# A change to a kernel

A Trainium2 kernel in raw Bass. Each change is traced through the code before it is run; then its result is given, and at the end why.

## The inputs

From the reference program:

~~~python
D_MODEL = 1024
BATCH = 1
SEQ = 512
DEPTH = 2
HEAD_DIM = 64
ROT_DIM = HEAD_DIM // 4
ROPE_THETA = 500000.0
NORM_EPS = 1e-6
Q_BLOCK = 128
D_FF = 2816
SB_HEADS = 4
NSA_HEADS = 8
NSA_GROUPS = 2
NSA_HPG = NSA_HEADS // NSA_GROUPS
NSA_CMP_LEN = 32
NSA_CMP_STRIDE = 16
NSA_CMP_HIDDEN = 2 * HEAD_DIM
NSA_SEL_LEN = 64
NSA_SEL_N = 16
NSA_WINDOW = 512
NSA_FORCED_SCORE = 1.0e4
DSA_HEADS = 4
DSA_IDX_HEADS = 8
DSA_IDX_DIM = 32
DSA_IDX_ROT = DSA_IDX_DIM // 4
DSA_TOPK = 256
SB_W = SB_HEADS * HEAD_DIM
NSA_QW = NSA_HEADS * HEAD_DIM
NSA_KVW = NSA_GROUPS * HEAD_DIM
DSA_QW = DSA_HEADS * HEAD_DIM
IN_WIDTHS = (SB_W, SB_W, SB_W,
             NSA_QW, NSA_KVW, NSA_KVW, NSA_KVW, NSA_KVW, NSA_KVW, NSA_KVW, 3 * NSA_HEADS,
             DSA_QW, HEAD_DIM, HEAD_DIM, DSA_IDX_HEADS * DSA_IDX_DIM, DSA_IDX_DIM, DSA_IDX_HEADS)
D_IN = sum(IN_WIDTHS)
DEPTH_2 = 1
HEADS_PER_GROUP = 8
DILATED_GROUPS = ((128, 1), (512, 4), (2048, 16))
N_GROUPS = len(DILATED_GROUPS)
def setup_inputs(seed=0):
    out = dict(first_inputs(seed))
    for name, value in second_inputs(seed + 1).items():
        if name != "x":
            out[name + "_2"] = value
    return out
def setup_inputs(seed=0):
    import zlib
    import numpy as np
    out = dict(_drawn_inputs(seed))
    spreads = {}
    factors = {'ffn1_norm': 2.922,
     'nsa_q_norm': 8.0,
     'nsa_k_norm': 8.0,
     'dsa_q_norm': 8.0,
     'dsa_k_norm': 8.0,
     'ffn2_norm': 4.012,
     'b_glu_2': 24.033,
     'b_conv_ln_2': 24.805,
     'rel_bias_table_2': 8.0,
     'g_pre_mix_2': 8.0,
     'b_dw_2': 31.689,
     'g_conv_ln_2': 8.0,
     'b_conv_out_2': 37.349,
     'g_post_mix_2': 8.0,
     'g_pre_ffn_2': 7.27,
     'g_post_ffn_2': 8.0}
    for name, (base, spread) in spreads.items():
        noise = np.random.default_rng([zlib.crc32(name.encode()), seed]).standard_normal(out[name].shape)
        drawn = base * np.exp(spread * noise) if base else spread * noise
        out[name] = jnp.asarray(drawn.astype(out[name].dtype))
    for name, factor in factors.items():
        out[name] = (out[name] * factor).astype(out[name].dtype)
    return out
~~~

## The kernel

This version passes the check below. Parts that the changes do not touch are left out, as marked.

~~~python
import math
from contextlib import ExitStack
import numpy as np
import concourse.bass as bass
from concourse import mybir
P = 128
F32 = mybir.dt.float32
F32R = mybir.dt.float32r
ALU = mybir.AluOpType
ACT = mybir.ActivationFunctionType
AX = mybir.AxisListType
D, S, L = 1024, 512, 2
KD = D // P
TB = S // P
# ... lines 15 to 19 left out
UNIT = 8 * P
SLOTS = 4
AHEAD = 3
FFN_UNITS = 2 * FT + KD * 3
HD, G, SB_H = 64, 2, 4
# ... lines 25 to 30 left out
CU = S + CW - 1
# ... lines 32 to 44 left out
def program(nc, A, out, layers=L, dumps=()):
# ... lines 46 to 49 left out
    h_hi = fixed.tensor("h_hi", KD * S, F32R)
    h_lo = fixed.tensor("h_lo", KD * S, F32R)
    raw = [fixed.tensor(f"unit_raw{s}", UNIT) for s in range(SLOTS)]
    w_hi_at = fixed.at
    w_hi = [fixed.tensor(f"unit_hi{s}", UNIT, F32R) for s in range(SLOTS)]
    w_lo = [fixed.tensor(f"unit_lo{s}", UNIT, F32R) for s in range(SLOTS)]
    cst = fixed.tensor("constants", A["constants"].shape[1])
    gains = fixed.tensor("gains", A["gains"].shape[1])
    tiny = fixed.tensor("norm_small", 8)
    eps_col = fixed.tensor("eps_col", 2)
    val = [fixed.tensor(f"val{i}", S) for i in range(2)]
    sq = [fixed.tensor(f"sq{i}", S) for i in range(2)]
    ssq = fixed.tensor("ssq", S)
# ... lines 63 to 65 left out
    inv_d = inv_d_sq[:, 0:1]
# ... lines 67 to 79 left out
    m_lo = part3.tensor("m_lo", KD * S, F32R)
# ... lines 81 to 94 left out
    zsq = val[0]
    kcn, hss, hstd, hrs = ssq[:, 0:P], ssq[:, P:P + 32], ssq[:, P + 32:P + 64], ssq[:, P + 64:P + 72]
# ... lines 97 to 101 left out
    relu, neg_s = val, sq
    index_s, picked, mask_k = ssq, val[0], val[1]
# ... lines 104 to 132 left out
    def rstd_col(b):
        return tiny[:, 4 + b:5 + b]
# ... lines 135 to 144 left out
    m_lo2 = merge.tensor("m_lo2", KD * S, F32R)
    ya = nc.alloc_sbuf_tensor_at("ya", [P, KD * S], F32, offset=merge.at)
    m_hi2 = merge.tensor("m_hi2", KD * S, F32R)
# ... lines 148 to 162 left out
    o_bank_cols = slice(256, 256 + HD)
    y_mix = nc.alloc_sbuf_tensor_at("y_mix", [P, KD * S], F32, offset=c_hi_at)
    bias_once = nc.dram_tensor("bias_once", (NG * NH2, BW), F32, kind="Internal").ap()
    bias_dram = nc.dram_tensor("bias_rows", (NG * NH2, P * BW), F32, kind="Internal").ap()
    def bc(name, i):
        return b2[:, B2[name][0] + i:B2[name][0] + i + 1]
    def tile(t, k, n=S):
        return t[:, k * n:(k + 1) * n]
    bank = [nc.alloc_psum_tensor(f"bank{i}", [P, S], F32) for i in range(8)]
    o_bank = bank[5][:, 256:256 + HD]
    sem = nc.alloc_semaphore
    gains_loaded, consts_loaded = sem("gains_loaded"), sem("constants_loaded")
    loaded = [sem(f"x_loaded{i}") for i in range(4)]
    raw_full = [sem(f"raw_full{s}") for s in range(SLOTS)]
# ... lines 177 to 188 stand in the diff
              "silu prod act_hi act_lo x_new sq zeroed ssq_add").split():
        s[n] = sem(n)
    nums = [v.num for v in s.values()]
    assert nums == list(range(nums[0], nums[0] + len(nums)))
    phase_sems = range(nums[0], nums[-1] + 1)
    def fence(e, f):
        e.drain().then_inc(arrived, 1)
        if e is nc.gpsimd:
            e.wait_ge(arrived, 4 * f + 4)
            e.sem_inc(passed, 1)
            e.sem_clear(phase_sems)
            e.drain().then_inc(released, 1)
        e.wait_ge(released, f + 1)
        e.sem_inc(passed, 1)
    def split_hi(act, r, u):
        act.wait_ge(raw_full[u % SLOTS], 16 * (r + u // SLOTS + 1))
        if not isinstance(r, int) or r * SLOTS + u >= SLOTS:
            act.wait_ge(unit_used, SLOTS * r + u - (SLOTS - 1) + 1)
        nc.scalar.activation(w_hi[u % SLOTS][:], raw[u % SLOTS][:], ACT.Copy).then_inc(unit_hi, 1)
    def split_lo(dve, r, u):
        dve.wait_ge(unit_hi, SLOTS * r + u + 1)
        nc.vector.tensor_tensor(w_lo[u % SLOTS][:], raw[u % SLOTS][:], w_hi[u % SLOTS][:].bitcast(F32),
                                ALU.subtract).then_inc(unit_lo, 1)
    def three(out_ap, w_h, w_l, r_h, r_l, first, last):
        nc.tensor.matmul(out_ap, w_h, r_h, start=first, stop=False)
        nc.tensor.matmul(out_ap, w_h, r_l, start=False, stop=False)
        return nc.tensor.matmul(out_ap, w_l, r_h, start=False, stop=last)
    def unit_product(pe, r, u, dst, hi, lo, k0=0, n=8, first=True, last=True, late=None, each=None):
        pe.wait_ge(unit_lo, SLOTS * r + u + 1)
        for k in range(n):
            w = slice(k * P, (k + 1) * P)
            if late is not None and k == n - 1:
                pe.wait_ge(late, n)
            if each is not None:
                pe.wait_ge(each, k + 1)
            mm = three(dst, w_hi[u % SLOTS][:, w], w_lo[u % SLOTS][:, w], tile(hi, k0 + k), tile(lo, k0 + k),
                       first and k == 0, last and k == n - 1)
        mm.then_inc(unit_used, 1)
    def both(e, body, last):
        if last:
            body(0)
            body(1, final=True)
        else:
            with e.Fori(0, 2) as i:
                body(i)
    def sum_pe(pe):
        pe.wait_ge(consts_loaded, 16)
# ... lines 236 to 250 stand in the diff
        dve.wait_ge(s["stat_rs"], use + 1)
        for b in range(TB):
            nc.vector.tensor_scalar(diag[:, b * P:(b + 1) * P], ident, tiny[:, 4 + b:5 + b], None,
                                    ALU.mult).then_inc(s["stat_diag"], 1)
        dve.wait_ge(s["rstd"], use + 1)
    def scaled_hi(act, xk, hk, gain):
        nc.scalar.activation(hk, xk, ACT.Copy, scale=gain).then_inc(s["h_hi"], 1)
    def scaled_lo(dve, xk, hk, lk, gain, no):
        dve.wait_ge(s["h_hi"], no)
# ... lines 260 to 268 stand in the diff
        unit_product(pe, r, 1, bank[2][:], h_hi, h_lo)
        spread_pe(pe, 0)
        gate_up(0, 1)
        with pe.Fori(1, FT // 2) as i:
            for t in range(2):
                pe.wait_ge(s["prod"], 2 * i + t - 1)
                gate_up(i, t)
        rd = r + FT // 2
        with pe.Fori(0, 2) as i:
            for t in range(4):
                pe.wait_ge(s["x_new"], 4 * i + t + 1)
                for j, n in enumerate((8, 8, 6)):
                    pe.wait_ge(s["act_lo"], 2 + min(8 * j + 8, FT))
                    unit_product(pe, rd + 3 * i, 3 * t + j, bank[4 + t % 2][:], act_hi, act_lo, 8 * j, n, j == 0, j == 2)
        if post:
            pe.wait_ge(s["ssq_add"], 2 + KD)
            stats_pe(pe, 1)
    def ffn_act(act, f, r, g=None, last=False):
        fence(act, f)
        stats_act(act, 0, eps_col[:, 0:1])
        with act.Fori(0, FT // 2) as i:
            for t in range(2):
                split_hi(act, r + i, 2 * t + AHEAD)
                act.wait_ge(s["gate"], 2 * i + t + 1)
                nc.scalar.activation(silu[t][:], silu[t][:], ACT.Silu).then_inc(s["silu"], 1)
                split_hi(act, r + i, 2 * t + 1 + AHEAD)
                act.wait_ge(s["prod"], 2 * i + t + 3)
                nc.scalar.activation(act_hi[:, bass.ds(2 * i * S + t * S, S)], val[t][:], ACT.Copy).then_inc(s["act_hi"], 1)
        rd = r + FT // 2
        res = y if last else x
        def down(i, final=False):
            for t in range(4):
                for j in range(3):
                    if not final or 3 * t + j + AHEAD < 12:
                        split_hi(act, rd + 3 * i, 3 * t + j + AHEAD)
                act.wait_ge(s["x_new"], 4 * i + t + 3)
                act.wait_ge(s["ssq_add"], 4 * i + t + 1)
                a = bass.ds(4 * i * S + t * S, S)
                nc.scalar.activation(sq[t % 2][:], res[:, a], ACT.Square).then_inc(s["sq"], 1)
                if not last:
                    scaled_hi(act, x[:, a], h_hi[:, a], gains[:, bass.ds(g + 4 * i + t, 1)])
        both(act, down, last)
        if last:
            stats_act(act, 1, eps_col[:, 0:1])
    def ffn_dve(dve, f, r, g=None, last=False):
        fence(dve, f)
        dve.sem_inc(s["prod"], 2)
# ... lines 316 to 318 left out
        dve.sem_inc(s["x_new"], 2)
        dve.sem_inc(s["act_lo"], 2)
        with dve.Fori(0, FT // 2) as i:
            for t in range(2):
                for gu in range(2):
                    split_lo(dve, r + i, 2 * t + gu + AHEAD)
                    if gu == 0:
                        dve.wait_ge(unit_used, SLOTS * (r + i) + 2 * t + 1 + 1)
                        dve.wait_ge(s["prod"], 2 * i + t + 1)
                        nc.vector.tensor_tensor(silu[t][:], bank[t][:], rs_ffn[:], ALU.mult).then_inc(s["gate"], 1)
                dve.wait_ge(unit_used, SLOTS * (r + i) + 2 * t + 2 + 1)
                dve.wait_ge(s["silu"], 2 * i + t + 1)
                dve.wait_ge(s["act_lo"], 2 * i + t + 1)
                nc.vector.tensor_tensor(val[t][:], silu[t][:], bank[2 + t][:], ALU.mult).then_inc(s["up"], 1)
                dve.wait_ge(s["up"], 2 * i + t + 1)
                nc.vector.tensor_tensor(val[t][:], val[t][:], rs_ffn[:], ALU.mult).then_inc(s["prod"], 1)
                dve.wait_ge(s["act_hi"], 2 * i + t + 1)
                a = bass.ds(2 * i * S + t * S, S)
                nc.vector.tensor_tensor(act_lo[:, a], val[t][:], act_hi[:, a].bitcast(F32),
                                        ALU.subtract).then_inc(s["act_lo"], 1)
        rd = r + FT // 2
        def down(i, final=False):
            for t in range(4):
                for j in range(3):
                    if not final or 3 * t + j + AHEAD < 12:
                        split_lo(dve, rd + 3 * i, 3 * t + j + AHEAD)
                dve.wait_ge(unit_used, SLOTS * (rd + 3 * i) + 3 * t + 3 + 1)
                a = bass.ds(4 * i * S + t * S, S)
                if last:
                    ins = nc.vector.tensor_copy(y[:, a], bank[4 + t % 2][:])
                else:
                    ins = nc.vector.scalar_tensor_tensor(out=x[:, a], in0=bank[4 + t % 2][:], scalar=0.5, in1=x[:, a],
                                                         op0=ALU.mult, op1=ALU.add)
                ins.then_inc(s["x_new"], 1)
                if not last:
                    scaled_lo(dve, x[:, a], h_hi[:, a], h_lo[:, a], gains[:, bass.ds(g + 4 * i + t, 1)], 4 * i + t + 1)
# ... lines 355 to 361 stand in the diff
        nc.gpsimd.memset(ssq[:], 0.0).then_inc(s["ssq_add"], 2)
        sum_squares(pool)
    def sum_squares(pool, use=0):
        for m in range(KD):
            pool.wait_ge(s["sq"], KD * use + m + 1)
            pool.wait_ge(s["ssq_add"], (KD + 2) * use + m + 2)
            nc.gpsimd.tensor_tensor(ssq[:], ssq[:], sq[m % 2][:], ALU.add).then_inc(s["ssq_add"], 1)
    NAT_BANKS = ([6, 7, 0, 1], [2, 3, 4, 5])
    def chunk_banks(c):
        return NAT_BANKS[(c + 1) % 2]
    def natural_unit(pe, r, u, banks, k0, nk, cols, first, last):
        pe.wait_ge(unit_lo, SLOTS * r + u + 1)
        for k in range(nk):
            w = slice(k * cols, (k + 1) * cols)
            for b in range(TB):
                t = slice((k0 + k) * S + b * P, (k0 + k) * S + (b + 1) * P)
                mm = three(bank[banks[b]][:, 0:cols], h_hi[:, t], h_lo[:, t], w_hi[u % SLOTS][:, w],
                           w_lo[u % SLOTS][:, w], first and k == 0, last and k == nk - 1)
        mm.then_inc(unit_used, 1)
# ... lines 381 to 387 left out
    def mix1_pe(pe, f, r):
        unit_product(pe, r, 0, bank[0][:], h_hi, h_lo, each=s["h_lo"])
        fence(pe, f)
        sum_pe(pe)
        for u in range(1, 6):
            unit_product(pe, r, u, bank[u][:], h_hi, h_lo)
            if u == 1:
                spread_pe(pe, 0)
        for u in range(6, 24):
            c = (u - 10) // 4 if u < 22 else 3
            j = (u - 10) % 4 if u < 22 else u - 22
            if j == 0:
                if c == -1:
                    pe.wait_ge(s["x_val"], 4)
                elif c == 0:
                    pe.wait_ge(s["sb_out"], 4)
                elif c == 1:
                    pe.wait_ge(s["v_out"], TB)
                elif c == 2:
# ... lines 407 to 417 left out
        for u in range(24, 32):
            kv, part = (u - 24) // 4, (u - 24) % 4
            pe.wait_ge(unit_lo, SLOTS * r + u + 1)
            pe.sem_inc(passed, 1)
            for i in range(8):
                pos, q = 8 * (part % 2) + i, 2 * kv + part // 2
                w = slice(i * P, (i + 1) * P)
                for xs, ws in ((xc_hi, w_hi), (xc_lo, w_hi), (xc_hi, w_lo)):
                    for g in range(G):
                        half = slice(64 * g, 64 * g + 64)
                        blocks = xs[q][half, :].rearrange("p (c l) -> p c l", l=STRIDE)[:, part // 2:part // 2 + NC, pos]
                        mm = nc.tensor.matmul(bank[[6, 7, 0, 1][2 * kv + g]][0:NC, 0:P], blocks, ws[u % SLOTS][half, w],
                                              start=(part == 0 and i == 0 and xs is xc_hi and ws is w_hi),
                                              stop=(part == 3 and i == 7 and ws is w_lo))
            mm.then_inc(unit_used, 1)
# ... lines 433 to 451 left out
    def mix1_act(act, f, r, l):
        fence(act, f)
        act.dma_start(mc[:], A["mixer_constants"]).then_inc(s["mixer_in"], 16)
        act.dma_start(gn[:], A["mixer_gains"][l]).then_inc(s["mixer_in"], 16)
        stats_act(act, 0, eps_col[:, 0:1])
        ends = {13: 0, 17: 1, 21: 2}
        act.wait_ge(s["mixer_in"], 32)
        for u in range(32):
            def out_t(c, b):
                act.wait_ge(s["turned"], 4 * c + b + 1)
                src = bank[chunk_banks(c)[b]][:, 0:512].rearrange("p (j t) -> p j t", j=4)
                dst = heads_t[:, 4 * c * S:4 * (c + 1) * S].rearrange("p (j t) -> p j t", j=4)[:, :, b * P:(b + 1) * P]
# ... lines 464 to 472 left out
            if u in (1, 2, 3, 4):
# ... lines 474 to 476 left out
                nc.scalar.activation(xc_hi[q][:, 0:S], val[q % 2][:], ACT.Copy).then_inc(s["x_hi"], 1)
            if u == 9:
                act.wait_ge(s["stat_rs"], 1)
                act.wait_ge(unit_used, SLOTS * r + u + 1 + 1)
                for b in range(TB):
                    nc.scalar.activation(v_nat[:, b * 512:(b + 1) * 512], bank[chunk_banks(-1)[b]][:], ACT.Copy, scale=rstd_col(b)).then_inc(s["v_out"], 1)
            if u in ends:
                act.wait_ge(unit_used, SLOTS * r + u + 1 + 1)
# ... lines 485 to 488 left out
            for c in range(3):
                for b, at in enumerate((14, 14, 15, 15)):
                    if u == at + 4 * c:
                        n = norm_heads[c]
                        act.wait_ge(s["head_sum"], 4 * c + b + 1)
                        nc.scalar.activation(hstd[:, b * 8:b * 8 + n], hss[:, b * 8:b * 8 + n], ACT.Sqrt,
                                             bias=eps_col[:, 0:1], scale=1.0 / HD).then_inc(s["head_std"], 1)
            if u == 23:
                act.wait_ge(unit_used, SLOTS * r + u + 1 + 1)
                for b in range(TB):
                    nc.scalar.activation(small[:, b * SMALL:(b + 1) * SMALL], bank[chunk_banks(3)[b]][:, 0:SMALL], ACT.Copy, scale=rstd_col(b)).then_inc(s["small_out"], 1)
            if u in (28, 31):
                kv = 0 if u == 28 else 1
                act.wait_ge(unit_used, SLOTS * r + (28 if kv == 0 else 32) + 1)
# ... lines 503 to 526 left out
    def mix1_dve(dve, f, r):
# ... lines 528 to 536 left out
        def squares(q, z, rows, n):
# ... lines 538 to 543 left out
            nc.vector.tensor_reduce(hss[rows, b * 8:b * 8 + n], zsq[rows, 0:n * HD].rearrange("p (h d) -> p h d", d=HD),
                                    AX.X, ALU.add).then_inc(s["head_sum"], 1)
# ... lines 546 to 566 left out
        for u in range(32):
            if u + AHEAD < 32:
                split_lo(dve, r, u + AHEAD)
            if u in (1, 2, 3, 4):
# ... lines 571 to 578 left out
                dve.wait_ge(unit_used, SLOTS * r + 2 + 1)
                link(nc.vector.tensor_tensor(val[q % 2][:], bank[q // 2][:], rs_full[:], ALU.mult))
                nc.vector.tensor_tensor(val[q % 2][:].rearrange("p (c l) -> p c l", l=STRIDE),
                                        val[q % 2][:].rearrange("p (c l) -> p c l", l=STRIDE),
                                        pe_t(q).unsqueeze(1).to_broadcast([P, S // STRIDE, STRIDE]), ALU.add).then_inc(s["x_val"], 1)
# ... lines 584 to 586 left out
            if 2 <= u < 6:
                dve.wait_ge(unit_used, SLOTS * r + u + 1 + 1)
                nc.vector.scalar_tensor_tensor(out=sb_t[:, (u - 2) * S:(u - 1) * S], in0=bank[u][:], scalar=QS if u < 4 else 1.0,
                                               in1=rs_full[:], op0=ALU.mult, op1=ALU.mult).then_inc(s["sb_out"], 1)
# ... lines 591 to 616 left out
    O_BANK = (4, 5, 4, 5, 7)
# ... lines 618 to 662 left out
    def mix2_pe(pe, f):
# ... lines 664 to 726 left out
        def compressed_values(b, bt):
            pe.wait_ge(s["cmp_pt"], b + 1)
            probs = cmp_t[:].rearrange("p (g q) -> p g q", g=G)
            for i in range(2):
                h = 2 * bt + i
                dst = bank[O_BANK[bt]][:].rearrange("p (g i q) -> p g i q", g=G, i=2)[:, :, i, :]
# ... lines 733 to 781 left out
    def mix2_act(act, f):
        fence(act, f)
        turns = [0]
        def stick(h, slot):
# ... lines 786 to 790 left out
            elif slot == LN_SLOT:
                act.wait_ge(s["sb_e"], h + 1)
                nc.scalar.activation(sb_a[:], sb_a[:], ACT.Ln, bias=one_col).then_inc(s["sb_ln"], 1)
# ... lines 794 to 814 left out
        for hi, v, _ in pairs:
            nc.scalar.activation(hi, v, ACT.Copy).then_inc(s["split_hi"], 1)
        for b in range(TB):
# ... lines 818 to 822 left out
            for j in range(SLOT_COUNT):
                n = JOBS * b + j
                if j < JOBS:
# ... lines 826 to 830 left out
                    nc.scalar.activation(prob[bt % 2][:, c * S:c * S + w], neg_s[n % 2][:, 0:w], ACT.Exp, scale=-1.0,
                                         bias=neg_m[:, m:m + 1], accum_out=den[:, m:m + 1]).then_inc(s["job_exp"], 1)
# ... lines 833 to 850 left out
            for i, (bk, tile0) in enumerate(((4, 2), (5, 4), (7, 6))):
                for g in range(2):
                    rows = slice(64 * g, 64 * g + 64)
                    dst = o_t[rows, tile0 * S:(tile0 + 2) * S].rearrange("p (i t) -> p i t", i=2)[:, :, b * P:(b + 1) * P]
# ... lines 855 to 859 left out
    def mix2_pool(pool, f, l):
        fence(pool, f)
        bias_copies_pool(pool, l)
        for b in range(TB):
            for bt in range(BATCHES):
                pool.wait_ge(s["coef"], BATCHES * b + bt + 1)
                tile3 = prob[bt % 2][:, 3 * S:3 * S + (b + 1) * P]
                nc.gpsimd.tensor_scalar(tile3, tile3, coef[:, place(b, bt, 3):place(b, bt, 4)], None, ALU.mult).then_inc(s["scaled_p"], 1)
    def mix2_dve(dve, f):
# ... lines 869 to 875 left out
        def stick(h, slot):
# ... lines 877 to 887 left out
            if slot == SP_SLOT:
                dve.wait_ge(s["sb_ln"], h + 1)
                nc.vector.scalar_tensor_tensor(out=sb_a[:], in0=sb_z[:], scalar=0.0, in1=sb_a[:], op0=ALU.max,
                                               op1=ALU.add).then_inc(s["sb_sp"], 1)
# ... lines 892 to 896 left out
        def index_sum(b, heads):
            for h in heads:
# ... lines 899 to 903 left out
                nc.vector.scalar_tensor_tensor(out=index_s[:, 0:n], in0=relu[q % 2][:, 0:n], scalar=sm[:, b, GATE + 24 + h:GATE + 25 + h],
                                               in1=prev, op0=ALU.mult, op1=ALU.add).then_inc(s["idx_acc"], 1)
        for i, (hi, v, lo) in enumerate(to_split()):
            dve.wait_ge(s["split_hi"], i + 1)
            nc.vector.tensor_tensor(lo, v, hi.bitcast(F32), ALU.subtract).then_inc(s["split_lo"], 1)
        for b in range(TB):
# ... lines 910 to 915 left out
            for g in range(G):
                last = nc.vector.tensor_tensor(cs[:, 4 * g:4 * g + 4, :], bank[(2, 7)[g]][:, 0:P].rearrange("p (h c) -> p h c", h=4),
# ... lines 918 to 929 left out
            nc.vector.tensor_tensor(cp, cp, cmp_m[:, 8:16].unsqueeze(2).to_broadcast([P, 8, NC]), ALU.mult).then_inc(s["cmp_scaled"], 1)
# ... lines 931 to 963 left out
    def mix3_pe(pe, f, r):
        fence(pe, f)
        with pe.Fori(0, KD) as m:
# ... lines 967 to 971 left out
            pe.wait_ge(unit_lo, SLOTS * (r + m) + 3 + 1)
# ... lines 973 to 976 left out
            mm.then_inc(unit_used, 1)
        pe.wait_ge(s["m_lo"], KD - 1)
        rd = r + KD
        with pe.Fori(0, 2) as i:
            for t in range(4):
                pe.wait_ge(s["x_new"], 4 * i + t + 1)
                unit_product(pe, rd + i, t, bank[6 + t % 2][:], m_hi, m_lo, late=s["m_lo"])
    def mix3_act(act, f, r, gn_col):
# ... lines 985 to 989 left out
        with act.Fori(0, KD) as m:
# ... lines 991 to 996 left out
            nc.scalar.activation(m_hi[:, bass.ds(m * S, S)], val[0][:], ACT.Copy).then_inc(s["m_hi"], 1)
        rd = r + KD
        with act.Fori(0, 2) as i:
            for t in range(4):
                split_hi(act, rd + i, t + AHEAD)
                act.wait_ge(s["x_new"], 4 * i + t + 3)
                act.wait_ge(s["ssq_add"], 4 * i + t + 1)
                a = bass.ds(4 * i * S + t * S, S)
                nc.scalar.activation(sq[t % 2][:], x[:, a], ACT.Square).then_inc(s["sq"], 1)
                scaled_hi(act, x[:, a], h_hi[:, a], gains[:, bass.ds(gn_col + 4 * i + t, 1)])
    def mix3_dve(dve, f, r, gn_col):
        fence(dve, f)
        dve.sem_inc(s["x_new"], 2)
        dve.sem_inc(s["gate_free"], 3)
        dve.sem_inc(s["branches"], 1)
# ... lines 1012 to 1016 left out
        with dve.Fori(0, KD) as m:
            for g in range(4):
                split_lo(dve, r + m, g + AHEAD)
                if g < 3:
                    dve.wait_ge(unit_used, SLOTS * (r + m) + g + 1 + 1)
# ... lines 1022 to 1025 left out
                    dve.sem_inc(s["gate_free"], 1)
            dve.wait_ge(unit_used, SLOTS * (r + m) + 4 + 1)
# ... lines 1028 to 1030 left out
            nc.vector.tensor_tensor(part[2][:], sig[2][:], bank[5][:], ALU.mult).then_inc(s["branches"], 1)
            dve.wait_ge(s["branches"], m + 2)
            nc.vector.tensor_tensor(part[0][:], part[0][:], part[1][:], ALU.add).then_inc(s["part_sum"], 1)
            dve.wait_ge(s["part_sum"], m + 1)
            nc.vector.tensor_tensor(val[0][:], part[0][:], part[2][:], ALU.add).then_inc(s["m_val"], 1)
            dve.wait_ge(s["m_hi"], m + 1)
            a = bass.ds(m * S, S)
            nc.vector.tensor_tensor(m_lo[:, a], val[0][:], m_hi[:, a].bitcast(F32), ALU.subtract).then_inc(s["m_lo"], 1)
        rd = r + KD
        with dve.Fori(0, 2) as i:
            for t in range(4):
                split_lo(dve, rd + i, t + AHEAD)
                dve.wait_ge(unit_used, SLOTS * (rd + i) + t + 1 + 1)
                a = bass.ds(4 * i * S + t * S, S)
                nc.vector.tensor_tensor(x[:, a], x[:, a], bank[6 + t % 2][:], ALU.add).then_inc(s["x_new"], 1)
                scaled_lo(dve, x[:, a], h_hi[:, a], h_lo[:, a], gains[:, bass.ds(gn_col + 4 * i + t, 1)], 4 * i + t + 1)
    def mix3_pool(pool, f):
        fence(pool, f)
        nc.gpsimd.memset(ssq[:], 0.0).then_inc(s["ssq_add"], 2)
# ... lines 1050 to 1070 left out
    def bias_copies_pool(pool, l):
# ... lines 1072 to 1074 left out
        pool.dma_start(bias_dram[bass.ds(n * l, n)].rearrange("h (a w) -> h a w", w=BW), rows).then_inc(bias_stored, 16)
# ... lines 1076 to 1084 left out
    def blk1_pe(pe, f, r):
        pe.wait_ge(s["h_lo"], 2)
# ... lines 1087 to 1153 left out
        for p in range(PAIRS):
            for i in range(6):
# ... lines 1156 to 1159 left out
                pe.wait_ge(unit_lo, SLOTS * r + u + 1)
# ... lines 1161 to 1166 left out
                mm.then_inc(unit_used, 1)
# ... lines 1168 to 1171 left out
    def blk1_act(act, f, r):
# ... lines 1173 to 1175 left out
        for u in range(12):
            split_hi(act, r, u + AHEAD)
            if u >= 8:
                act.wait_ge(unit_used, SLOTS * r + u + 1 + 1)
                for k in (2 * u - 16, 2 * u - 15):
                    act.wait_ge(s["h_f32"], k + 1)
                    nc.scalar.activation(tile(h_hi, k), val[k % 2][:], ACT.Copy).then_inc(s["h_hi"], 1)
            if u % 4 == 3:
                g = u // 4
                act.wait_ge(s["stat_rs"], 1)
                act.wait_ge(unit_used, SLOTS * r + u + 1 + 1)
# ... lines 1187 to 1190 left out
        for u in range(12, 28):
            c, j = divmod(u - 12, 2)
            split_hi(act, r, u + AHEAD)
            if j == 1:
                act.wait_ge(unit_used, SLOTS * r + u + 1 + 1)
                if c >= 2:
                    act.wait_ge(s["glu"], c - 1)
                nc.scalar.activation(sq[c % 2][:], bank[5 + 2 * (c % 2)][:], ACT.Sigmoid, bias=bc("b_gate", c)).then_inc(s["sig"], 1)
# ... lines 1199 to 1215 left out
        for p in range(PAIRS):
            for i in range(6):
# ... lines 1218 to 1221 left out
                act.wait_ge(unit_used, SLOTS * r + u + 1 + 1)
# ... lines 1223 to 1230 left out
    def blk1_dve(dve, f, r):
        fence(dve, f)
        stats_dve(dve, 0)
        nc.vector.tensor_copy(ssq[:], bank[6][:]).then_inc(s["rs_out"], 1)
        dve.wait_ge(s["rs_out"], 1)
        def normalised(k):
            if k >= 2:
                dve.wait_ge(s["h_lo"], k - 1)
            g = 3 * L * KD + k
            nc.vector.scalar_tensor_tensor(out=val[k % 2][:], in0=tile(x, k), scalar=gains[:, g:g + 1], in1=ssq[:],
                                           op0=ALU.mult, op1=ALU.mult).then_inc(s["h_f32"], 1)
        def normalised_lo(k):
            dve.wait_ge(s["h_hi"], k + 1)
            nc.vector.tensor_tensor(tile(h_lo, k), val[k % 2][:], tile(h_hi, k).bitcast(F32), ALU.subtract).then_inc(s["h_lo"], 1)
        taps = [(c, k) for c in range(KD) for k in range(CW)]
        at = [0]
        def convolve(count, tiles):
            while count > 0 and at[0] < len(taps) and taps[at[0]][0] < tiles:
# ... lines 1249 to 1256 left out
                else:
                    dst = val[0][:] if k < CW - 1 else u_conv[:, u0 + CW - 1:u0 + CU]
                    ins = nc.vector.scalar_tensor_tensor(out=dst, in0=u_conv[:, u0 + k:u0 + k + S], scalar=w, in1=val[0][:],
                                                         op0=ALU.mult, op1=ALU.add)
# ... lines 1261 to 1263 left out
        for u in range(12):
            split_lo(dve, r, u + AHEAD)
# ... lines 1266 to 1273 left out
        for u in range(12, 28):
            c, j = divmod(u - 12, 2)
            split_lo(dve, r, u + AHEAD)
            if j == 1:
                dve.wait_ge(unit_used, SLOTS * r + u + 1 + 1)
                dve.wait_ge(s["sig"], c + 1)
                nc.vector.scalar_tensor_tensor(out=u_conv[:, c * CU + CW - 1:(c + 1) * CU], in0=bank[4 + 2 * (c % 2)][:],
                                               scalar=bc("b_value", c), in1=sq[c % 2][:], op0=ALU.add, op1=ALU.mult).then_inc(s["glu"], 1)
            convolve(5, (u - 11) // 2)
        def slot(p, t):
            if 0 <= t - 2 < 8:
# ... lines 1285 to 1289 left out
                nc.vector.tensor_scalar(o2[:, b * 512 + h * HD:b * 512 + (h + 1) * HD], o_bank, rden2[:, n:n + 1], None,
                                        ALU.mult).then_inc(s["o_out"], 1)
            if t < 8:
# ... lines 1293 to 1298 left out
                for g, (c0, w) in enumerate(spans(b)[0]):
                    off = (256, 768, 1280)[g]
                    ins = nc.vector.tensor_tensor_reduce(out=neg_s2[:, c0:c0 + w], in0=bank[2 + g][:, 0:w],
                                                         in1=bias_t[h % 2][:, off - w:off], scale=-1.0, scalar=3e38,
                                                         op0=ALU.add, op1=ALU.min, accum_out=neg_m3[:, g:g + 1])
# ... lines 1304 to 1307 left out
        for p in range(PAIRS):
            for i in range(6):
                u = 28 + 6 * p + i
                split_lo(dve, r, u + AHEAD)
# ... lines 1312 to 1319 left out
    def blk1_pool(pool, f):
        fence(pool, f)
        pool.wait_ge(bias_stored, 16 * L)
# ... lines 1323 to 1330 left out
    def blk2_pe(pe, f, r):
        fence(pe, f)
# ... lines 1333 to 1342 left out
        for u in range(4):
            pe.wait_ge(unit_lo, SLOTS * r + u + 1)
            for i in range(2):
                if 2 * u + i >= 2:
                    pe.wait_ge(s["ya_out"], 2 * u + i - 1)
                for k in range(4):
                    w = slice((4 * i + k) * P, (4 * i + k + 1) * P)
                    mm = three(bank[i][:], w_hi[u][:, w], w_lo[u][:, w], tile(o_hi2, k), tile(o_lo2, k), k == 0, k == 3)
            mm.then_inc(unit_used, 1)
            if u == 2:
                pe.wait_ge(s["ssq_add"], 2 + KD)
                sum_pe(pe)
        spread_pe(pe, 0)
        pe.wait_ge(s["ya_out"], KD)
        with pe.Fori(0, 2) as i:
            for t in range(4):
                pe.wait_ge(s["m_val"], 4 * i + t + 1)
                for j in range(3):
                    hi, lo = (c_hi, c_lo) if j == 2 else (h_hi, h_lo)
                    if j == 2:
# ... lines 1363 to 1374 stand in the diff
            act.wait_ge(s["o_tr"], t + 1)
            nc.scalar.activation(tile(o_hi2, t), bank[t % 2][:], ACT.Copy).then_inc(s["o_hi"], 1)
        def square(k):
            act.wait_ge(s["centred"], k + 1)
            act.wait_ge(s["ssq_add"], k + 1)
            nc.scalar.activation(sq[k % 2][:], u_conv[:, k * CU + CW - 1:(k + 1) * CU], ACT.Square).then_inc(s["sq"], 1)
        def attention_out(u):
            act.wait_ge(unit_used, SLOTS * r + u + 1 + 1)
            for i in range(2):
                nc.scalar.activation(tile(ya, 2 * u + i), bank[i][:], ACT.Copy).then_inc(s["ya_out"], 1)
        split_hi(act, r, AHEAD)
        for u, tiles in enumerate(((0, 1, 2), (3, 4, 5), (6, 7))):
# ... lines 1387 to 1389 left out
            split_hi(act, r, u + 1 + AHEAD)
        stats_act(act, 0, eps_col[:, 1:2])
        for k in range(KD):
            act.wait_ge(s["c_norm"], k + 1)
            nc.scalar.activation(val[k % 2][:], val[k % 2][:], ACT.Silu, bias=bc("b_ln", k)).then_inc(s["c_val"], 1)
            act.wait_ge(s["c_val"], k + 1)
            nc.scalar.activation(tile(c_hi, k), val[k % 2][:], ACT.Copy).then_inc(s["c_hi"], 1)
            if k == 0:
                attention_out(3)
        with act.Fori(0, 2) as i:
            for t in range(4):
                for j in range(3):
                    split_hi(act, r + 1 + 3 * i, 3 * t + j + AHEAD)
                    if j < 2:
                        act.wait_ge(unit_used, SLOTS * (r + 1 + 3 * i) + 3 * t + j + 1 + 1)
                        act.wait_ge(s["branches"], 4 * i + t + 1)
# ... lines 1406 to 1424 stand in the diff
        dve.sem_inc(s["branches"], 1)
        dve.sem_inc(s["x_new"], 2)
        for t in range(4):
            dve.wait_ge(s["o_hi"], t + 1)
            nc.vector.tensor_tensor(tile(o_lo2, t), bank[t % 2][:], tile(o_hi2, t).bitcast(F32), ALU.subtract).then_inc(s["o_lo"], 1)
        dve.wait_ge(s["mean"], 1)
        for k in range(KD):
            uk = u_conv[:, k * CU + CW - 1:(k + 1) * CU]
            nc.vector.tensor_tensor(uk, uk, bank[5][:], ALU.subtract).then_inc(s["centred"], 1)
        for u in range(AHEAD):
            split_lo(dve, r, u + AHEAD)
        stats_dve(dve, 0)
        for k in range(KD + 1):
            if k < KD:
                if k >= 2:
                    dve.wait_ge(s["c_lo"], k - 1)
                nc.vector.scalar_tensor_tensor(out=val[k % 2][:], in0=u_conv[:, k * CU + CW - 1:(k + 1) * CU],
                                               scalar=bc("g_ln", k), in1=bank[6][:], op0=ALU.mult, op1=ALU.mult).then_inc(s["c_norm"], 1)
            if k >= 1:
                dve.wait_ge(s["c_hi"], k)
                nc.vector.tensor_tensor(tile(c_lo, k - 1), val[(k - 1) % 2][:], tile(c_hi, k - 1).bitcast(F32),
                                        ALU.subtract).then_inc(s["c_lo"], 1)
            if k == 0:
                split_lo(dve, r, 2 * AHEAD)
        with dve.Fori(0, 2) as i:
            for t in range(4):
                for j in range(3):
                    split_lo(dve, r + 1 + 3 * i, 3 * t + j + AHEAD)
                dve.wait_ge(unit_used, SLOTS * (r + 1 + 3 * i) + 3 * t + 3 + 1)
                dve.wait_ge(s["sig"], 8 * i + 2 * t + 2)
                a = bass.ds(4 * i * S + t * S, S)
                nc.vector.tensor_tensor(part2_[0][:], sig2[0][:], ya[:, a], ALU.mult)
                nc.vector.scalar_tensor_tensor(out=part2_[1][:], in0=bank[3 * (t % 2) + 2][:], scalar=b2[:, bass.ds(B2["b_conv_out"][0] + 4 * i + t, 1)],
                                               in1=sig2[1][:], op0=ALU.add, op1=ALU.mult).then_inc(s["branches"], 1)
                dve.wait_ge(s["branches"], 4 * i + t + 2)
                nc.vector.tensor_tensor(val[t % 2][:], part2_[0][:], part2_[1][:], ALU.add).then_inc(s["m_val"], 1)
                dve.wait_ge(s["m_hi"], 4 * i + t + 1)
                nc.vector.tensor_tensor(m_lo2[:, a], val[t % 2][:], m_hi2[:, a].bitcast(F32), ALU.subtract).then_inc(s["m_lo"], 1)
        with dve.Fori(0, 2) as i:
            for t in range(4):
                split_lo(dve, r + 7 + i, t + AHEAD)
# ... lines 1466 to 1493 stand in the diff
        @block.sync
        def _(sp):
            sp.dma_start(gains[:], A["gains"]).then_inc(gains_loaded, 16)
            sp.dma_start(x[:, 0:2 * S], A["x"][:, 0:2 * S]).then_inc(loaded[0], 16)
            sp.dma_start(raw[0][:], A["units"][0]).then_inc(raw_full[0], 16)
            for i in range(1, 4):
                sp.dma_start(x[:, 2 * i * S:2 * (i + 1) * S], A["x"][:, 2 * i * S:2 * (i + 1) * S]).then_inc(loaded[i], 16)
            for q in range(1, SLOTS):
                sp.dma_start(raw[q][:], A["units"][q]).then_inc(raw_full[q], 16)
            sp.dma_start(cst[:], A["constants"]).then_inc(consts_loaded, 16)
            with sp.Fori(1, n_units // SLOTS) as r:
                for q in range(SLOTS):
# ... lines 1506 to 1512 stand in the diff
        def _(pe):
            pe.sem_inc(unit_used, 1)
            bias_rows_pe(pe)
            with pe.Fori(0, L) as l:
                r, f = l * PER_LAYER, l * PHASES
                ffn_pe(pe, f, r)
                mix1_pe(pe, f + 1, r + 17)
                mix2_pe(pe, f + 2)
                mix3_pe(pe, f + 3, r + 25)
                ffn_pe(pe, f + 4, r + 35)
            blk1_pe(pe, F2, R2)
            blk2_pe(pe, F2 + 1, R2 + 13)
            ffn_pe(pe, F2 + 2, R2 + 22, post=True)
        @block.scalar
        def _(act):
# ... lines 1528 to 1530 left out
            for m in range(KD):
                act.wait_ge(loaded[m // 2], 16)
                scaled_hi(act, tile(x, m), tile(h_hi, m), gains[:, m:m + 1])
                if m >= 3:
                    act.wait_ge(s["ssq_add"], m - 2)
                nc.scalar.activation(sq[m % 2][:] if m else ssq[:], tile(x, m), ACT.Square).then_inc(s["sq"], 1)
                if m == 1:
                    split_hi(act, 0, 0)
            for u in range(1, AHEAD):
                split_hi(act, 0, u)
            with act.Fori(0, L) as l:
# ... lines 1542 to 1551 left out
        def _(dve):
            nc.vector.memset(eps_col[:, 0:1], EPS)
            nc.vector.memset(eps_col[:, 1:2], LN_EPS)
            dve.wait_ge(gains_loaded, 16)
            for m in range(KD):
                dve.wait_ge(loaded[m // 2], 16)
                scaled_lo(dve, tile(x, m), tile(h_hi, m), tile(h_lo, m), gains[:, m:m + 1], m + 1)
                if m == 1:
                    split_lo(dve, 0, 0)
                if m >= 1:
                    dve.wait_ge(s["sq"], m + 1)
                    if m >= 2:
                        dve.wait_ge(s["ssq_add"], m - 1)
                    nc.vector.tensor_tensor(ssq[:], ssq[:], sq[m % 2][:], ALU.add).then_inc(s["ssq_add"], 1)
            for u in range(1, AHEAD):
                split_lo(dve, 0, u)
            dve.wait_ge(consts_loaded, 16)
            with dve.Fori(0, L) as l:
# ... lines 1570 to 1577 left out
            ffn_dve(dve, F2 + 2, R2 + 22, last=True)
        @block.gpsimd
        def _(pool):
            bias_rows_pool(pool)
            with pool.Fori(0, L) as l:
                f = l * PHASES
                ffn_pool(pool, f)
                fence(pool, f + 1)
                mix2_pool(pool, f + 2, l)
                mix3_pool(pool, f + 3)
                ffn_pool(pool, f + 4)
# ... lines 1589 to 1594 stand in the diff
def whole_units(w):
    return column_tiles(w).reshape(-1, P, UNIT)
def gate_up_units(w):
    return w.reshape(KD, P, 2, FT, P).transpose(3, 2, 1, 0, 4).reshape(2 * FT, P, UNIT)
def down_units(w):
    tiles = column_tiles(w)
    units = np.zeros((KD, 3, P, 8, P), np.float32)
    for j, n in enumerate((8, 8, 6)):
        units[:, j, :, :n] = tiles[:, :, 8 * j:8 * j + n]
    return units.reshape(3 * KD, P, UNIT)
def natural_units(w):
# ... lines 1606 to 1677 left out
def layout(a):
    units = []
    for l in range(L):
# ... lines 1681 to 1683 left out
    gains = [columns(a[n][l]) for l in range(L) for n in ("ffn1_norm", "mix_norm", "ffn2_norm")]
    gains += [columns(a[n][0]) for n in ("g_pre_mix_2", "g_pre_ffn_2")]
# ... lines 1686 to 1691 left out
    return dict(
# ... lines 1693 to 1695 left out
        gains=np.concatenate(gains, 1),
# ... lines 1697 to 1712 left out
~~~

## The check

Each version is built for the chip and then run in the instruction-level simulator with its race detector on. The run must end, and the outputs must be finite and agree with the reference within bounds. A version can fail by a data race, a semaphore race, a deadlock, NaN or inf, wrong values, a read of memory that it has not written, or a refusal by the build. The simulator fills memory that was never written with NaN and refuses most reads of bytes that still belong to an earlier tile.

## Change 1, to the kernel above

~~~diff
--- before.py
+++ after.py
@@ -177,12 +177,12 @@
     unit_hi, unit_lo, unit_used = sem("unit_hi_done"), sem("unit_lo_done"), sem("unit_used")
     arrived, released = sem("arrived"), sem("released")
     passed = sem("passed")
-    stored, x_final = sem("stored"), sem("x_final")
+    stored, x_final, x_final_pool = sem("stored"), sem("x_final"), sem("x_final_pool")
     bias_made, bias_stored = sem("bias_made"), sem("bias_stored")
     bias_in = [sem(f"bias_in{i}") for i in range(2)]
     s = {}
     for n in ("gains_in bias_tab_in bias_mm bias_out_a bias_out_v glu qk_out o_out conv job_parts mean centred c_norm c_val c_hi c_lo ya_out x_post y_norm "
-              "stat_sum stat_std stat_rs stat_diag rstd h_f32 h_hi h_lo "
+              "sq_summed stat_sum stat_std stat_rs stat_diag rstd h_f32 h_hi h_lo "
               "dve_step x_val x_hi x_lo pad sb_out v_out t_out turned roped small_out hid cmp_mm cmp_turned mixer_in zn head_sum head_std gates vcb_zero "
               "job_red job_sc job_exp job_tr job_pv pt_out gate up gate_free rs_out hid_n hid_tr split_hi split_lo coef scaled_a scaled_p cmp_scaled sb_z sb_sp sb_c sb_w sb_o sb_d sb_zm sb_abs sb_e sb_ln idx_mm idx_relu idx_acc "
               "cmp_sc cmp_exp cmp_tr cmp_pt cmp_o cmp_sub merged_o o_hi o_lo o_tr sig branches part_sum m_val m_hi m_lo "
@@ -236,15 +236,21 @@
         for b in range(TB):
             mm = nc.tensor.matmul(bank[7][:, b:b + 1], ssq[:, b * P:(b + 1) * P], inv_d, start=True, stop=True)
         mm.then_inc(s["stat_sum"], 1)
+    def tile_sum_pe(pe, k, no, dst):
+        pe.wait_ge(s["sq"], no)
+        for b in range(TB):
+            mm = nc.tensor.matmul(dst[:, b:b + 1], sq[k % 2][:, b * P:(b + 1) * P], inv_d, start=(k == 0 and b == 0), stop=(k == KD - 1),
+                                  skip_group_check=True)
+        mm.then_inc(s["sq_summed"], 1)
     def spread_pe(pe, use):
         pe.wait_ge(s["stat_diag"], TB * (use + 1))
         nc.tensor.matmul(bank[6][:], ones, diag[:], start=True, stop=True).then_inc(s["rstd"], 1)
     def stats_pe(pe, use):
         sum_pe(pe)
         spread_pe(pe, use)
-    def stats_act(act, use, eps):
+    def stats_act(act, use, eps, sums=None):
         act.wait_ge(s["stat_sum"], use + 1)
-        nc.scalar.activation(tiny[:, 0:TB], bank[7][:, 0:TB], ACT.Sqrt, bias=eps).then_inc(s["stat_std"], 1)
+        nc.scalar.activation(tiny[:, 0:TB], bank[7][:, 0:TB] if sums is None else sums[:, 0:TB], ACT.Sqrt, bias=eps).then_inc(s["stat_std"], 1)
     def stats_dve(dve, use):
         dve.wait_ge(s["stat_std"], use + 1)
         nc.vector.reciprocal(tiny[:, 4:4 + TB], tiny[:, 0:TB]).then_inc(s["stat_rs"], 1)
@@ -260,9 +266,23 @@
         nc.vector.scalar_tensor_tensor(out=lk, in0=xk, scalar=gain, in1=hk.bitcast(F32), op0=ALU.mult,
                                        op1=ALU.subtract).then_inc(s["h_lo"], 1)
     def ffn_pe(pe, f, r, post=False):
-        unit_product(pe, r, 0, bank[0][:], h_hi, h_lo, each=s["h_lo"])
-        fence(pe, f)
-        sum_pe(pe)
+        if post:
+            pe.wait_ge(unit_lo, SLOTS * r + 1)
+            for k in range(KD + 1):
+                if k < KD:
+                    pe.wait_ge(s["h_lo"], k + 1)
+                    w = slice(k * P, (k + 1) * P)
+                    mm = three(bank[0][:], w_hi[0][:, w], w_lo[0][:, w], tile(h_hi, k), tile(h_lo, k), k == 0, k == KD - 1)
+                    if k == KD - 1:
+                        mm.then_inc(unit_used, 1)
+                if k >= 1:
+                    tile_sum_pe(pe, k - 1, 2 * KD + k, bank[7])
+            fence(pe, f)
+            pe.sem_inc(s["stat_sum"], 1)
+        else:
+            unit_product(pe, r, 0, bank[0][:], h_hi, h_lo, each=s["h_lo"])
+            fence(pe, f)
+            sum_pe(pe)
         def gate_up(i, t):
             for gu in range(2):
                 unit_product(pe, r + i, 2 * t + gu, bank[t + 2 * gu][:], h_hi, h_lo)
@@ -355,7 +375,7 @@
         both(dve, down, last)
         if last:
             stats_dve(dve, 1)
-            post_dve(dve, y, "g_post_ffn", x_final)
+            post_dve(dve)
     def ffn_pool(pool, f):
         fence(pool, f)
         pool.wait_ge(s["stat_sum"], 1)
@@ -1363,12 +1383,16 @@
                         pe.wait_ge(s["c_lo"], KD)
                     unit_product(pe, r + 1 + 3 * i, 3 * t + j, bank[3 * (t % 2) + j][:], hi, lo)
         pe.wait_ge(s["m_lo"], KD - 1)
-        with pe.Fori(0, 2) as i:
-            for t in range(4):
-                pe.wait_ge(s["x_new"], 4 * i + t + 1)
-                unit_product(pe, r + 7 + i, t, bank[6 + t % 2][:], m_hi2, m_lo2, late=s["m_lo"])
-        pe.wait_ge(s["ssq_add"], 4 + 2 * KD)
-        stats_pe(pe, 1)
+        for m in range(KD):
+            pe.wait_ge(s["x_new"], m + 1)
+            if m >= 2:
+                pe.wait_ge(s["sq"], KD + m - 1)
+            unit_product(pe, r + 7 + m // 4, m % 4, bank[6 + m % 2][:], m_hi2, m_lo2, late=s["m_lo"])
+            if m >= 1:
+                tile_sum_pe(pe, m - 1, KD + m, bank[5])
+        tile_sum_pe(pe, KD - 1, 2 * KD, bank[5])
+        pe.sem_inc(s["stat_sum"], 1)
+        spread_pe(pe, 1)
     def blk2_act(act, f, r):
         fence(act, f)
         for t in range(4):
@@ -1406,19 +1430,21 @@
                         nc.scalar.activation(sig2[j][:], bank[3 * (t % 2) + j][:], ACT.Sigmoid).then_inc(s["sig"], 1)
                 act.wait_ge(s["m_val"], 4 * i + t + 3)
                 nc.scalar.activation(m_hi2[:, bass.ds(4 * i * S + t * S, S)], val[t % 2][:], ACT.Copy).then_inc(s["m_hi"], 1)
-        with act.Fori(0, 2) as i:
-            for t in range(4):
-                split_hi(act, r + 7 + i, t + AHEAD)
-                act.wait_ge(s["x_new"], 4 * i + t + 3)
-                act.wait_ge(s["ssq_add"], KD + 2 + 4 * i + t + 1)
-                nc.scalar.activation(sq[t % 2][:], y_mix[:, bass.ds(4 * i * S + t * S, S)], ACT.Square).then_inc(s["sq"], 1)
-        stats_act(act, 1, eps_col[:, 0:1])
+        for m in range(KD):
+            split_hi(act, r + 7 + m // 4, m % 4 + AHEAD)
+            act.wait_ge(unit_used, SLOTS * (r + 7) + m + 1 + 1)
+            if m == 0:
+                act.wait_ge(s["ssq_add"], KD + 2)
+            if m >= 2:
+                act.wait_ge(s["sq_summed"], m - 1)
+            nc.scalar.activation(sq[m % 2][:], bank[6 + m % 2][:], ACT.Square).then_inc(s["sq"], 1)
+        stats_act(act, 1, eps_col[:, 0:1], bank[5])
         for k in range(KD):
             act.wait_ge(s["x_post"], k + 1)
-            act.wait_ge(s["ssq_add"], 2 * KD + 4 + k + 1)
-            nc.scalar.activation(sq[k % 2][:], tile(x, k), ACT.Square).then_inc(s["sq"], 1)
             g = (3 * L + 1) * KD + k
             scaled_hi(act, tile(x, k), tile(h_hi, k), gains[:, g:g + 1])
+            act.wait_ge(s["sq_summed"], KD + k - 1)
+            nc.scalar.activation(sq[k % 2][:], tile(x, k), ACT.Square).then_inc(s["sq"], 1)
     def blk2_dve(dve, f, r):
         fence(dve, f)
         dve.sem_inc(s["m_val"], 2)
@@ -1466,28 +1492,37 @@
                 dve.wait_ge(unit_used, SLOTS * (r + 7 + i) + t + 1 + 1)
                 nc.vector.tensor_copy(y_mix[:, bass.ds(4 * i * S + t * S, S)], bank[6 + t % 2][:]).then_inc(s["x_new"], 1)
         stats_dve(dve, 1)
-        post_dve(dve, y_mix, "g_post_mix", s["x_post"], split=True)
+        for k in range(KD + 1):
+            if k < KD:
+                if k >= 2:
+                    dve.wait_ge(s["x_post"], k - 1)
+                nc.vector.scalar_tensor_tensor(out=val[k % 2][:], in0=tile(y_mix, k), scalar=bc("g_post_mix", k), in1=bank[6][:],
+                                               op0=ALU.mult, op1=ALU.mult).then_inc(s["y_norm"], 1)
+            if k >= 1:
+                g = (3 * L + 1) * KD + k - 1
+                scaled_lo(dve, tile(x, k - 1), tile(h_hi, k - 1), tile(h_lo, k - 1), gains[:, g:g + 1], k)
     def blk2_pool(pool, f):
         fence(pool, f)
         nc.gpsimd.memset(ssq[:], 0.0).then_inc(s["ssq_add"], 2)
         sum_squares(pool)
-        pool.wait_ge(s["stat_sum"], 1)
-        nc.gpsimd.memset(ssq[:], 0.0).then_inc(s["ssq_add"], 2)
-        sum_squares(pool, 1)
-        pool.wait_ge(s["stat_sum"], 2)
-        nc.gpsimd.memset(ssq[:], 0.0).then_inc(s["ssq_add"], 2)
-        sum_squares(pool, 2)
-    def post_dve(dve, y, gain, done, split=False):
         for k in range(KD):
-            if k >= 2:
-                dve.wait_ge(done, k - 1)
-            nc.vector.scalar_tensor_tensor(out=val[k % 2][:], in0=tile(y, k), scalar=bc(gain, k), in1=bank[6][:],
+            pool.wait_ge(s["y_norm"], k + 1)
+            nc.gpsimd.tensor_tensor(tile(x, k), tile(x, k), val[k % 2][:], ALU.add).then_inc(s["x_post"], 1)
+    def post_dve(dve):
+        for k in range(KD):
+            if k >= 2 and k % 2 == 0:
+                dve.wait_ge(x_final, k // 2)
+            elif k >= 2:
+                dve.wait_ge(x_final_pool, k // 2)
+            nc.vector.scalar_tensor_tensor(out=val[k % 2][:], in0=tile(y, k), scalar=bc("g_post_ffn", k), in1=bank[6][:],
                                            op0=ALU.mult, op1=ALU.mult).then_inc(s["y_norm"], 1)
-            dve.wait_ge(s["y_norm"], k + 1)
-            nc.vector.tensor_tensor(tile(x, k), tile(x, k), val[k % 2][:], ALU.add).then_inc(done, 1)
-            if split:
-                g = (3 * L + 1) * KD + k
-                scaled_lo(dve, tile(x, k), tile(h_hi, k), tile(h_lo, k), gains[:, g:g + 1], k + 1)
+            if k % 2 == 0:
+                dve.wait_ge(s["y_norm"], k + 1)
+                nc.vector.tensor_tensor(tile(x, k), tile(x, k), val[k % 2][:], ALU.add).then_inc(x_final, 1)
+    def post_pool(pool):
+        for k in range(1, KD, 2):
+            pool.wait_ge(s["y_norm"], k + 1)
+            nc.gpsimd.tensor_tensor(tile(x, k), tile(x, k), val[k % 2][:], ALU.add).then_inc(x_final_pool, 1)
     PER_LAYER, PHASES = 52, 5
     R2, F2 = L * PER_LAYER, L * PHASES
     with nc.Block() as block:
@@ -1506,7 +1541,10 @@
                     sp.wait_ge(unit_lo, SLOTS * r + q - (SLOTS - 1))
                     sp.dma_start(raw[q][:], A["units"][SLOTS * r + q]).then_inc(raw_full[q], 16)
             for k in range(KD):
-                sp.wait_ge(x_final, k + 1)
+                if k % 2 == 0:
+                    sp.wait_ge(x_final, k // 2 + 1)
+                else:
+                    sp.wait_ge(x_final_pool, k // 2 + 1)
                 sp.dma_start(out[:, k * S:(k + 1) * S], tile(x, k)).then_inc(stored, 16)
             sp.wait_ge(stored, 16 * KD)
         @block.tensor
@@ -1589,6 +1627,7 @@
             blk1_pool(pool, F2)
             blk2_pool(pool, F2 + 1)
             ffn_pool(pool, F2 + 2)
+            post_pool(pool)
 def column_tiles(w):
     k, c = w.shape
     return w.reshape(k // P, P, c // P, P).transpose(2, 1, 0, 3)
~~~

### Trace

1. The hunks, in order.
 - Semaphores: `x_final_pool` is new, and `sq_summed` joins the phase list.
 - `tile_sum_pe` is new: four matmuls of `sq[k%2]` by `inv_d` into columns 0..3 of `dst`. `stats_act` gets `sums`.
 - `ffn_pe` with `post` interleaves unit 0 (`bank[0]`) with tile sums into `bank[7]`, then fence, then `sem_inc(stat_sum)`.
 - `ffn_dve` calls `post_dve(dve)`.
 - `blk2_pe`: an unrolled merge product in banks 6/7, tile sums in `bank[5]`, `sem_inc(stat_sum)`, spread.
 - `blk2_act`: squares read `bank[6 + m % 2]`, and later squares read x.
 - `blk2_dve` and `blk2_pool`: the residual add moves to Pool.
 - `post_dve`/`post_pool` split the final adds by parity. Stores wait on two semaphores, and `post_pool` is called last.

2. Does the tile sum accumulate correctly? At k=0, b=0 `start` is true and clears the bits of the whole bank on its quadrants. For b=1..3 the bits of their columns are clear, so they overwrite. For k=1..7 all four columns add. The Trainium skill's PSUM page states this rule. Eight tiles over 128 partitions scaled by `inv_d` give the mean that `sum_pe` formed from `ssq`. The values hold.

3. Counts of `s["sq"]` in blk2: LayerNorm gives 1..8, y squares 9..16, x squares 17..24. `tile_sum_pe(pe, m - 1, KD + m, bank[5])` at m=1 waits 9 (y tile 0), at m=4 waits 12 (tile 3), and the last call waits 16. In the ffn, `2 * KD + k` at k=1 is 17 and at k=8 is 24. Each names the tile it reads.

4. Slots of `sq`. ACT at m=2 waits `sq_summed` 1 (tile 0 read); at m=7 it waits 6 (tile 5, same slot). In the x loop k=0 waits 7 (tile 6), k=1 waits 8 (tile 7), k=2 waits 9 (first ffn tile), k=7 waits 14. All are met before the fence clears the phase semaphores. At m=0 `ssq_add` 10 shows that Pool has finished the LayerNorm squares, so both slots are free.

5. Can the merge loop lock? PE m=0 needs `x_new` 1, covered by the credit of 2. Unit 0 lets ACT square 0 (sq 9) and DVE copy 0 (x_new 3). PE m=1 runs unit 1, then waits 9. PE m=2 needs `x_new` 3 and `sq` 9; m=7 needs `x_new` 8 and `sq` 14. ACT m=7 needs `sq_summed` 6, issued by PE at m=6. Its `split_hi` for unit m+3 needs unit m-1 used, which is already issued. No cycle.

6. Is `bank[5]` free at m=1? Its last reader is the DVE branch instruction of tile 7. Unit 0 waits `late=s["m_lo"]` at 8, which follows that read. Closed.

7. Who reads `bank[6 + m % 2]` after unit m? ACT: `act.wait_ge(unit_used, SLOTS * (r + 7) + m + 1 + 1)`, then Square from `bank[6 + m % 2]`. DVE: `dve.wait_ge(unit_used, SLOTS * (r + 7 + i) + t + 1 + 1)`, then `tensor_copy(y_mix..., bank[6 + t % 2][:])`. For m=0 both wait for the same value and read bank 6 on all 128 partitions. The removed ACT code waited `x_new` 4i+t+3 and read `y_mix` in SBUF, so it followed the copy and did not touch the bank. Does anything now order the two? ACT m=0 waits only `unit_used` and `ssq_add` 10. DVE waits nothing from ACT beyond `unit_hi` through `split_lo`, and ACT issues that split before its Square. So the reads are unordered. The Trainium skill's PSUM page counts ScalarE read against VectorE read on one bank and quadrant as a collision, with wrong data returned. The same holds for every m up to 7.

8. Does `pe.sem_inc(s["stat_sum"], 1)` in blk2 mean that the sums are complete? Preceding it is `tile_sum_pe(pe, KD - 1, 2 * KD, bank[5])`, whose last matmul increments only `sq_summed`. The increment is a separate instruction with no drain. The PSUM page says a sequencer increment fires once earlier work is dispatched, not complete. `stats_act` waits only `stat_sum` 2 and then reads `bank[5][:, 0:TB]`. ACT's latest `sq_summed` wait before that is 6, for tile 5. Nothing proves that tiles 6 and 7 have landed in `bank[5]`. This is a second unordered pair, a TensorE write against a ScalarE read.

9. Is the same idiom in `ffn_pe` faulty? There `fence(pe, f)` drains PE before the increment, and the clear comes before it. `bank[7]` is complete and `stat_sum` reaches 1 cleanly. ffn Pool then zeroes `ssq`, which no longer has a reader.

10. `bank[7]` for the ffn tile sums: its readers were DVE copy 7 and ACT square 7. PE gets there after `h_lo` 1, which follows the DVE stats and post work, and `sq` 17 follows ACT square 7. `spread_pe` on bank 6 waits `stat_diag` 8, behind copy 6, and PE has waited for ACT square 6.

11. Residual on Pool: all operands are SBUF (`x`, `val`). DVE k=2 waits `x_post` 1 before rewriting `val[0]`; k=7 waits 6. Pool waits `y_norm` k+1, ACT waits `x_post` k+1, and DVE `scaled_lo` waits `h_hi` k. The chain covers each read of x.

12. Final phase: DVE k=2 waits `x_final` 1 (tile 0), k=3 waits `x_final_pool` 1 (tile 1), and k=7 waits 3 (tile 5). Stores wait k//2+1 on the matching semaphore, with 4 increments each. The parity is sound.

13. Weighing: arithmetic, slots and counts hold. Two places lack order. ACT and DVE read the same merge bank from the same trigger at each m, met first. ACT also reads `bank[5]` behind an increment not tied to matmul completion. Either is a PSUM race or bank conflict. The forecast is a data race report; the remaining doubt is whether read against read is flagged and how a bare increment on PE is modelled.

Verdict before the run: it fails with a data race (chance of passing: 24 in 100).

### Result

The version failed with a data race.

~~~text
PsumBankConflict: PSUM bank conflict (core 0): DVE READ(bank6) and the earlier Activation READ(bank6) both use PSUM bank 6, partitions 0-31, and nothing orders them: the earlier instruction is Activation instruction #1806 and engine DVE is only synchronized with Activation instructions through #1805.
Prior Instruction I-10021 : ACT Activation wait:S[ssq_add]>=10 out=[dt.float32@sq0_70_set:[[512, 128], [1, 512]]] in=[dt.float32@bank6_set:[[512, 128], [1, 512]], 0, 1, 0] func=ActivationFunctionType.Square  update:S[sq]++1
Current Instruction I-13608 : DVE TensorCopy out=[dt.float32@y_mix_163_set:R[DVE_tmp_13615][[4096, 128], [1, 512]]] in=[dt.float32@bank6_set:[[512, 128], [1, 512]]]  update:S[x_new]++1
~~~

## Trying a fix

Step 7 found it. `ssq_add` >= 10 and `sq0` mark Activation #1806 (I-10021) as Square at m=0; DVE I-13608, synchronized only through #1805, is copy 0 from `bank6`. ACT must also wait for the copy's `x_new`, m + 3. Step 8's `bank[5]` read gets `sq_summed` KD.

~~~diff
--- before.py
+++ after.py
@@ -1434,4 +1434,5 @@
             split_hi(act, r + 7 + m // 4, m % 4 + AHEAD)
             act.wait_ge(unit_used, SLOTS * (r + 7) + m + 1 + 1)
+            act.wait_ge(s["x_new"], m + 3)
             if m == 0:
                 act.wait_ge(s["ssq_add"], KD + 2)
@@ -1439,4 +1440,5 @@
                 act.wait_ge(s["sq_summed"], m - 1)
             nc.scalar.activation(sq[m % 2][:], bank[6 + m % 2][:], ACT.Square).then_inc(s["sq"], 1)
+        act.wait_ge(s["sq_summed"], KD)
         stats_act(act, 1, eps_col[:, 0:1], bank[5])
         for k in range(KD):
~~~

With its credit of 2, `x_new` reaches m + 3 when copy m ends, so each Square follows the DVE read; PE refills the bank only after `sq`. At m=7 the wait also orders the last `y_mix` copies before DVE reads them. `sq_summed` 8 is raised by the last matmul into `bank[5]`. DVE's copy needs only splits that ACT has already issued, so no cycle appears. A hidden fault in the residual or final phase is the remaining risk. Chance of passing: 83 in 100.

The patched version passed the check.

The passing run confirms the order from copy m to Square m, and no further fault showed; the patched version was not run on a chip. The patch is a cure that keeps the squares reading `bank[6 + m % 2]`. It gives up the overlap of each Square with the copy of its tile. The `unit_used` wait beside it is now implied by `x_new`. The wait on `sq_summed` for `KD` was not tested alone; by the code it closes step 8.

## Why change 1 failed

The rule is on the Trainium skill's PSUM page: two engines on one bank and quadrant need an order, reads included. Before the change, ACT waited for `x_new` and squared `y_mix` from SBUF, so it did not touch the bank.

A chip would be harmed when the reads overlap: the page measured ScalarE-read with VectorE-read as a `PSUM_COLLISION`, with mostly wrong data. This kernel on a chip: not run.

The trace in hindsight. Step 7 decided it, and the doubt whether read against read is flagged is settled: it is.

The doubt about `pe.sem_inc(s["stat_sum"], 1)` in step 8 is not settled by a run. The failing run stopped at bank 6, and the patched version carried both waits. By the PSUM page it is a real second fault, because a sequencer increment shows dispatch only. The patched version leaves the bare increment in place, but ACT now also waits for `sq_summed` to reach `KD`, which the last tile's matmul raises. Whether step 8 alone would fail the check: not run.

The trace did not list DVE's reads of `y_mix` after its own copies. In the failing version the last `x_new` count that any printed line waits for is 8, which with the credit of 2 is copy 5. That is no further fault: before those reads `stats_dve` waits for `stat_rs` 2, which DVE's `reciprocal` raises behind copy 7 in the same queue. The new wait, which reaches 10 at m=7, orders copies 6 and 7 a second time.

To carry over. When a read is moved from an SBUF copy to the PSUM bank itself, list every other engine that reads or writes that bank in the same quadrants and find the wait between them, since on trn2 overlapping reads of one bank and quadrant by two engines also collide. When a sum's completion is signalled, check that the increment sits on the last matmul or a later one, or behind a drain or PE's own wait that covers that matmul, or that the reader also waits for a count which the last matmul or a later one raises.
